# A change to a kernel

A Trainium2 kernel in Tile. Each change is traced through the code before it is run; then its result is given, and at the end why.

## The inputs

From the reference program:

~~~python
D_MODEL = 2048
BATCH = 1
SEQ = 256
DEPTH = 1
N_META = 16
N_HEADS = 16
HEAD_DIM = 128
D_ATTN = N_HEADS * HEAD_DIM
KV_RANK = 256
IDX_HEADS = 8
IDX_DIM = 64
TOPK_MAX = 256
POOL_WINDOWS = (2, 4, 8, 16)
N_POOL_GROUPS = 4
D_POOL = D_MODEL // 2
POOL_GROUP = D_POOL // N_POOL_GROUPS
D_FF = 4 * D_MODEL
Q_BLOCK = 128
EPS = 1e-6
SPLIT_SIZES = (D_ATTN, KV_RANK, IDX_HEADS * IDX_DIM, IDX_DIM, IDX_HEADS, D_POOL, D_MODEL, D_MODEL)
N_IN = sum(SPLIT_SIZES)
kernel_name = "hybrid_dsa_multiscale_pool_gated"
_drawn_inputs = setup_inputs
def setup_inputs(seed: int = 0) -> dict:
    key = jax.random.key(seed)
    ks = jax.random.split(key, 17)
    f32 = jnp.float32
    def nrm(k, shape, fan_in):
        return jax.random.normal(k, shape, f32) * (fan_in ** -0.5)
    def gain(k, shape):
        return 1.0 + 0.02 * jax.random.normal(k, shape, f32)
    return {
        "x": jax.random.normal(ks[0], (BATCH, SEQ, D_MODEL), f32),
        "meta_tokens": jax.random.normal(ks[1], (N_META, D_MODEL), f32),
        "norm_mix_g": gain(ks[2], (DEPTH, D_MODEL)),
        "w_in": nrm(ks[3], (DEPTH, D_MODEL, N_IN), D_MODEL),
        "kv_norm_g": gain(ks[4], (DEPTH, KV_RANK)),
        "idx_k_norm_g": gain(ks[5], (DEPTH, IDX_DIM)),
        "w_uk": nrm(ks[6], (DEPTH, N_HEADS, KV_RANK, HEAD_DIM), KV_RANK),
        "w_uv": nrm(ks[7], (DEPTH, N_HEADS, KV_RANK, HEAD_DIM), KV_RANK),
        "w_attn_o": nrm(ks[8], (DEPTH, D_ATTN, D_MODEL), D_ATTN),
        "w_pool": nrm(ks[9], (DEPTH, N_POOL_GROUPS, POOL_GROUP, POOL_GROUP), POOL_GROUP),
        "pool_scale": gain(ks[10], (DEPTH, D_POOL)),
        "w_pool_o": nrm(ks[11], (DEPTH, D_POOL, D_MODEL), D_POOL),
        "w_out": nrm(ks[12], (DEPTH, D_MODEL, D_MODEL), D_MODEL),
        "norm_mlp_g": gain(ks[13], (DEPTH, D_MODEL)),
        "w_mlp_in": nrm(ks[14], (DEPTH, D_MODEL, D_FF), D_MODEL),
        "w_mlp_out": nrm(ks[15], (DEPTH, D_FF, D_MODEL), D_FF),
        "final_norm_g": gain(ks[16], (D_MODEL,)),
    }
def setup_inputs(seed=0):
    import zlib
    import numpy as np
    out = dict(_drawn_inputs(seed))
    spreads = {}
    factors = {'norm_mix_g': 3.267,
     'kv_norm_g': 8.0,
     'idx_k_norm_g': 4.654,
     'pool_scale': 18.448,
     'norm_mlp_g': 10.769,
     'final_norm_g': 8.441}
    for name, (base, spread) in spreads.items():
        noise = np.random.default_rng([zlib.crc32(name.encode()), seed]).standard_normal(out[name].shape)
        drawn = base * np.exp(spread * noise) if base else spread * noise
        out[name] = __import__('jax').numpy.asarray(drawn.astype(out[name].dtype))
    for name, factor in factors.items():
        out[name] = (out[name] * factor).astype(out[name].dtype)
    return out
~~~

## The kernel

This version passes the check below. Parts that the changes do not touch are left out, as marked.

~~~python
# ... lines 1 to 4 stand in the diff
from concourse.masks import make_identity
from concourse._compat import with_exitstack
F32 = mybir.dt.float32
F32R = mybir.dt.float32r
AF = mybir.ActivationFunctionType
ALU = mybir.AluOpType
AX = mybir.AxisListType
PSUM = bass.MemoryType.PSUM
P = 128
D = 2048
KC = D // P
S = 256
NM = 16
L = S + NM
# ... lines 19 to 22 left out
IDIM = 64
TOPK = L // 4
# ... lines 25 to 27 left out
EPS = 1e-6
WIN = (2, 4, 8, 16)
C_Q = 0
C_KV = D
C_QI = C_KV + R
C_KI = C_QI + IH * IDIM
C_P = C_KI + IDIM + IH
C_GA = C_P + NG * GRP
C_GB = C_GA + D
N0 = NM + P
N1 = L
SC = N0 + N1
NEG = -1.5e38
REPL = -3.0e38
BIG = 3.0e38
NSLOT = 40
NPLAIN = 18
RAW_BUFS = 3
# ... lines 46 to 54 stand in the diff
        self.low = min(self.low, len(self.free))
        return t
    def put(self, t):
        self.free.append(t)
def flat(slot):
    return slot.rearrange("p a b -> p (a b)")
@with_exitstack
def decoder_layer(ctx, tc, x, meta, g_mix, w_in, kv_g, ik_g, w_uk, w_uv, w_ao, w_pool,
                  pool_scale, w_po, w_out, g_mlp, w1, w2, g_fin, out):
    nc = tc.nc
    x, out, w_in, w_ao, w_po, w_out, w1, w2 = x[0], out[0], w_in[0], w_ao[0], w_po[0], w_out[0], w1[0], w2[0]
    w_uk, w_uv, w_pool = w_uk[0], w_uv[0], w_pool[0]
    act = ctx.enter_context(tc.tile_pool(name="act", bufs=1))
# ... lines 68 to 81 stand in the diff
    def mbank():
        return pm.tile([P, 512], F32, tag="m", name="m")
    def split_psum(dst, ps, n, rows=P):
        A.copy(dst[:rows, 0, :n], ps)
        V.tensor_tensor(out=dst[:rows, 1, :n], in0=ps, in1=dst.bitcast(F32)[:rows, 0, :n], op=ALU.subtract)
    def split_sbuf(dst, src, n):
        A.copy(dst[:, 0, :n], src)
        V.tensor_tensor(out=dst[:, 1, :n], in0=src, in1=dst.bitcast(F32)[:, 0, :n], op=ALU.subtract)
    def split_scaled(dst, ps, n, col):
        A.activation(dst[:, 0, :n], ps, AF.Copy, scale=col)
        V.scalar_tensor_tensor(out=dst[:, 1, :n], in0=ps, scalar=col, in1=dst.bitcast(F32)[:, 0, :n],
                               op0=ALU.mult, op1=ALU.subtract)
    def split_stages(dst, src, n):
        return [lambda: A.copy(dst[:, 0, :n], src),
                lambda: V.tensor_tensor(out=dst[:, 1, :n], in0=src, in1=dst.bitcast(F32)[:, 0, :n],
                                        op=ALU.subtract)]
    def pair(ps, dst=None):
        b = evp.tile([P, S], F32, tag="b", bufs=3, name="b")
        t = evp.tile([P, S], F32, tag="t", bufs=5, name="t") if dst is None else dst
        return t, [lambda: A.copy(b, ps[:, 1]),
                   lambda: V.tensor_tensor(out=t, in0=ps[:, 0], in1=b, op=ALU.add)]
    def split_pair(dst, ps):
        t, st = pair(ps)
        return st + split_stages(dst, t, S)
    def wave(jobs):
        for w in range(max(len(st) + j for j, st in enumerate(jobs))):
            for j, st in enumerate(jobs):
                if 0 <= w - j < len(st):
                    st[w - j]()
    def mm3(ps, wh, wl, xh, xl, first, last):
        T.matmul(ps, wh, xh, start=first, stop=False)
# ... lines 113 to 120 stand in the diff
    ms = [plain.get() for _ in range(4)]
    def load_x(dst, s):
        for t in range(2):
# ... lines 124 to 132 stand in the diff
    G.dma_start(out=grow2[16:24, :], in_=gain_rows(pool_scale))
    G.dma_start(out=grow2[24:26, :], in_=gain_rows(kv_g))
    G.dma_start(out=grow2[26:27, 0:IDIM], in_=ik_g)
    G.dma_start(out=grow2[26:27, IDIM:P], in_=ik_g)
    gcol = cst.tile([P, 43], F32, name="gcol")
    units = deque()
    loading = [None]
    blocks = []
    class Block:
# ... lines 142 to 147 stand in the diff
            blocks.append(Block(u, src, shape, mm, pops))
        return blocks[-len(halves)]
    def load_unit(part=None):
        if units:
            if not part:
                u = units.popleft()
                u["raw"] = wraw.tile([P, 2048], F32, tag="raw", name="raw")
                loading[0] = u
            u = loading[0]
            if part is None:
                u["load"](u["raw"])
            else:
                u["load"](u["raw"], (2 * part, 2 * part + 2))
    def convert(i):
        if i >= len(blocks):
# ... lines 163 to 168 left out
    def split_block(b, i):
# ... lines 170 to 178 left out
        else:
            hi = wsp.tile([P, 1024], F32R, tag="hi", name="hi")
            lo = wsp.tile([P, 1024], F32R, tag="lo", name="lo")
            hv = hi[:, 0:a * n].rearrange("p (a n) -> p a n", a=a)
            lv = lo[:, 0:a * n].rearrange("p (a n) -> p a n", a=a)
            if i == 0:
                for kk in range(a):
                    A.copy(hv[:, kk], src[:, kk])
                    V.tensor_tensor(out=lv[:, kk], in0=src[:, kk], in1=hv.bitcast(F32)[:, kk], op=ALU.subtract)
                b.hi, b.lo = hv, lv
                return
            A.copy(hv, src)
            if POOL_FROM <= i < POOL_TO and a == 2:
                for e, kk in ((G, 1), (V, 0)):
                    e.tensor_tensor(out=lv[:, kk], in0=src[:, kk], in1=hv.bitcast(F32)[:, kk], op=ALU.subtract)
# ... lines 194 to 199 stand in the diff
    pools = deque()
    gates = deque()
    pool_a, pool_b = [], []
    def pop_side():
        if pool_b:
            pool_b.pop()()
        if pool_a:
            pool_b.append(pool_a.pop()())
        if side:
            if side[0][1] is None or side[0][1]():
                side.popleft()[0]()
        elif pools:
            pool_a.append(pool_tile(pools.popleft()))
        elif gates and not pool_b:
            sigmoid(gates.popleft())
    def w_unit(w, k0, c0, ncol, mm, last=False):
        def load(raw, ks=(0, 4)):
            a, b = ks
            nc.sync.dma_start(out=raw[:, a * ncol:b * ncol].rearrange("p (k n) -> p k n", n=ncol),
                              in_=w[(k0 + a) * P:(k0 + b) * P, c0:c0 + ncol].rearrange("(k p) n -> p k n", p=P))
# ... lines 220 to 226 stand in the diff
            def go(hi, lo):
                if k == 0:
                    st["ps"] = [gbank() for _ in range(tiles)]
                wides = [wide is not None and wide[j] for j in range(tiles)]
                pss = [st["ps"][j][:, 0:L] if wides[j] else st["ps"][j].rearrange("p (a n) -> p a n", a=2)
                       for j in range(tiles)]
                todo = [(j, kk) for j in range(tiles) for kk in range(2)]
                if k == 0 and lead:
                    todo.sort(key=lambda jk: jk[1])
                for j, kk in todo:
                    ps = pss[j]
                    xt, o = rhs(k + kk)
                    wh, wl = hi[:, kk, j * P:(j + 1) * P], lo[:, kk, j * P:(j + 1) * P]
                    f, l = k + kk == 0, k + kk == nk - 1
                    if wides[j]:
                        mm3(ps, wh, wl, xt[:, 0, :], xt[:, 1, :], f, l)
                    else:
# ... lines 244 to 250 stand in the diff
            b = w_unit(w, 4 * u, c0, ncol, mm, u == nk // 4 - 1)
            first = first or b
        return first
    def slab_n(w, k_base, c0, lhs, nk, done):
        st = {}
        def mm(k):
            kb = k - k_base
            def go(hi, lo):
                if kb == 0:
                    st["ps"] = [gbank() for _ in range(2)]
                for t in range(2):
                    ps = st["ps"][t]
                    for kk in range(2):
                        xh, xl = lhs(kb + kk, t)
                        f, l = kb + kk == 0, kb + kk == nk - 1
                        T.matmul(ps, xh, hi[:, kk], start=f, stop=False)
                        T.matmul(ps, xh, lo[:, kk], start=False, stop=False)
                        T.matmul(ps, xl, hi[:, kk], start=False, stop=l)
                if kb + 2 == nk:
                    wave([done(t, st["ps"][t]) for t in range(2)])
            return go
        first = None
        for u in range(nk // 4):
            b = w_unit(w, k_base + 4 * u, c0, 512, mm, u == nk // 4 - 1)
            first = first or b
        return first
    def slab_last(w, k_base, c0, lhs, nk, done):
        kept = []
        def half_mm(ps, t, i, c=slice(0, 512)):
            hi, lo = ([w[:, c] for w in part] for part in kept[i])
            for kk in range(2):
                xh, xl = lhs(2 * i + kk, t)
# ... lines 283 to 286 left out
        ps = []
        def mm(k):
            i = (k - k_base) // 2
            def go(hi, lo):
                if i == 0:
                    ps.extend(gbank() for _ in range(3))
                kept.append((hi, lo) if isinstance(hi, list) else ([hi[:, 0], hi[:, 1]], [lo[:, 0], lo[:, 1]]))
                half_mm(ps[0], 0, i)
                if i == nk // 2 - 1:
                    done(0, [ps[0][:, 0:256], ps[0][:, 256:512]])
                    for h in range(2):
                        for n in range(nk // 2):
                            half_mm(ps[1 + h][:, 0:256], 1, n, slice(256 * h, 256 * h + 256))
                    done(1, [ps[1][:, 0:256], ps[2][:, 0:256]])
# ... lines 301 to 321 left out
    def push_kv_norm():
        env = {}
# ... lines 324 to 346 left out
        def s4():
            kvf = kvraw["t"]
            for cc in range(2):
                t = slots.get()
                split_sbuf(t, kvf[:, cc, :], L)
                ckv.append(t)
            for k in ("sq", "r"):
                plain.put(env[k])
            plain.put(kvraw["t"])
        for f in (s0, s1, s2, s2b, s2c, s3, s4):
            push(f)
    def done_a2(j, ps):
        if j < 2:
            t = slots.get()
            qi.append(t)
            return split_pair(t, ps)
# ... lines 363 to 369 stand in the diff
        def s1():
            raw = kw["raw"]
            ps = mbank()
            for t in range(2):
                T.transpose(ps[:, t * P:(t + 1) * P], raw[:, 0, NM + t * P:NM + (t + 1) * P], ident)
            for t in range(2):
                A.activation(wn[t], ps[:, t * P + IDIM:t * P + IDIM + IH], AF.Copy, scale=r_w[:, t:t + 1])
            V.tensor_tensor(out=raw[0:IDIM, 1, :], in0=raw[0:IDIM, 0, :], in1=rbc[0:IDIM], op=ALU.mult)
        def s1b():
            env["sq"] = plain.get()
            A.activation(env["sq"][0:IDIM, 0, :], kw["raw"][0:IDIM, 1, :], AF.Square)
        def s2():
            raw = kw["raw"]
            ps = mbank()
            T.matmul(ps[:, 0:L], ones[0:IDIM, :], env["sq"][0:IDIM, 0, :], start=True, stop=True)
# ... lines 385 to 407 left out
        def score(h):
            def go():
                rl = flat(env["rl"][h % 2])
                b = (h % 2) * IDIM
                q, k = qi[h // 2], kw["k"]
                ps = mbank()
                for t, c0, n in ((0, 0, N0), (1, N0, N1)):
                    qh = q[b:b + IDIM, 0, t * P:(t + 1) * P]
                    ql = q[b:b + IDIM, 1, t * P:(t + 1) * P]
                    mm3(ps[:, c0:c0 + n], qh, ql, k[b:b + IDIM, 0, 0:n], k[b:b + IDIM, 1, 0:n], True, True)
                for t, c0, n in ((0, 0, N0), (1, N0, N1)):
                    A.activation(rl[:, c0:c0 + n], ps[:, c0:c0 + n], AF.Relu, scale=r_i[:, t:t + 1])
                if h > 0:
                    acc(h - 1)
            return go
        def acc(h):
# ... lines 424 to 444 left out
        def rnd(r):
            last = (r + 1) * 8 > TOPK
            def go():
                work = flat(env["work"])
                for t in range(2):
                    w0, n = SEC[t]
                    V.max(env["m8"][t], work[:, w0:w0 + n])
                    if last:
                        V.memset(env["m8"][t][:, TOPK % 8:8], BIG)
                        n += 8 - TOPK % 8
                    V.match_replace(work[:, w0:w0 + n], env["m8"][t], work[:, w0:w0 + n], REPL)
# ... lines 456 to 477 left out
    def kv_block(m):
        def load(raw):
            for kind, w in ((0, w_uk), (1, w_uv)):
                nc.sync.dma_start(out=raw[:, kind * 512:(kind + 1) * 512].rearrange("p (a e) -> p a e", e=DH),
                                  in_=w[2 * m:2 * m + 2].rearrange("h (c p) e -> p (h c) e", p=P))
        def go(hi, lo):
            hi = hi.rearrange("p k (h c e) -> p k h c e", h=2, c=2)
            lo = lo.rearrange("p k (h c e) -> p k h c e", h=2, c=2)
# ... lines 486 to 506 left out
        at, pops = KV_AT, 0
# ... lines 508 to 511 left out
    def push_attention():
        env = {}
        def s1(h):
            def go():
# ... lines 516 to 524 left out
                st = stp.tile([P, 8], F32, tag="st", name="st")
# ... lines 526 to 532 left out
        def s1b(h):
            sm, st = env[h]
            f = flat(sm)
            for t, c0, n in ((0, 0, N0), (1, N0, N1)):
                A.activation(f[:, c0:c0 + n], f[:, c0:c0 + n], AF.Exp, bias=st[:, t:t + 1],
                             accum_out=st[:, 2 + t:3 + t])
        def s2(h):
            sm, st = env[h]
# ... lines 541 to 544 left out
        def s3(h):
            def go():
# ... lines 547 to 564 left out
        def s4(h):
            def go():
# ... lines 567 to 585 left out
        def both(f, g):
            def go():
                for h in (f, g):
                    if h is not None:
                        h()
# ... lines 591 to 597 left out
    def done_q(s):
        def go(j, ps):
            t = slots.get()
            def last():
                qT[4 * s + j] = t
            return split_pair(t, ps) + [last]
# ... lines 604 to 612 left out
    def done_ga(s):
        def go(j, ps):
            if j % 2 == 0:
                ga.append(plain.get())
            return scaled_pair(half(ga, 4 * s + j), ps)
# ... lines 618 to 625 left out
    def done_gb(s):
        def go(j, ps):
            if j % 2 == 0:
                bq.append(plain.get())
            b = half(bq, 4 * s + j)
            if s == 3 and j == 3:
                for k in range(KC):
                    slots.put(hT[k])
            if j % 2 == 0:
                return scaled_pair(b, ps)
            return scaled_pair(b, ps) + [lambda t=bq[-1]: gates.append(t)]
# ... lines 637 to 640 left out
    def done_p(s):
        def go(j, ps):
            i = 4 * s + j
            if i % 2 == 0:
                praw.append(plain.get())
            return [scaled(praw[i // 2][:, i % 2, :], ps, L), lambda: pools.append(i)]
        return go
    def pool_tile(i):
        g = i // 2
        p = praw[i // 2][:, i % 2, :]
        tmp = plain.get()
# ... lines 652 to 670 left out
    def pool_blocks():
        def load(raw):
            nc.sync.dma_start(out=raw.rearrange("p (a n) -> p a n", n=GRP),
                              in_=w_pool.rearrange("g (c p) n -> p (g c) n", p=P))
        def mm(hf):
            def go(hi, lo):
                for g in range(2):
                    gg = 2 * hf + g
                    for j in range(2):
                        ps = gbank()[:, 0:S]
                        for c in range(2):
                            y = yT[2 * gg + c]
                            mm3(ps, hi[:, 2 * g + c, j * P:(j + 1) * P], lo[:, 2 * g + c, j * P:(j + 1) * P],
                                y[:, 0, 0:S], y[:, 1, 0:S], c == 0, c == 1)
                        t = slots.get()
                        split_scaled(t, ps, S, gcol[:, 32 + 2 * gg + j:33 + 2 * gg + j])
                        bp.append(t)
                    for c in range(2):
                        slots.put(yT.pop(2 * gg + c))
# ... lines 690 to 692 left out
        add_unit(load, [(src(hf), (4, GRP), mm(hf), 0) for hf in range(2)])
# ... lines 694 to 696 left out
    def done_e(s):
        def go(j, ps):
            b = half(bq, 4 * s + j)
            if s == 3 and j == 3:
                for t in bp:
                    slots.put(t)
            t, st = pair(ps)
            return st + [lambda: V.tensor_tensor(out=b, in0=t, in1=b, op=ALU.mult)]
# ... lines 705 to 708 left out
    def done_d(s):
        def go(j, ps):
            i = 4 * s + j
            g, b = half(ga, i), half(bq, i)
            t = slots.get()
            a, st = pair(ps)
            def last():
                mg.append(t)
                if i % 2:
                    plain.put(ga[i // 2])
                    plain.put(bq[i // 2])
                if i == KC - 1:
                    for h in range(H):
                        slots.put(oT[h])
            return st + [lambda: V.tensor_tensor(out=a, in0=a, in1=g, op=ALU.mult),
                         lambda: V.tensor_tensor(out=a, in0=a, in1=b, op=ALU.add)] + split_stages(t, a, S) + [last]
        return go
    hr = [[None] * 4 for _ in range(2)]
    ss = cst.tile([P, 2, 5], F32, name="ss")
    V.memset(ss, 0.0)
# ... lines 729 to 735 stand in the diff
                G.dma_start(out=flat(hr[t][s])[:, 0:512], in_=x[t * P:(t + 1) * P, s * 512:(s + 1) * 512])
    def lhs_mg(k, t):
        return mg[k][:, 0, t * P:(t + 1) * P], mg[k][:, 1, t * P:(t + 1) * P]
    def square_piece(t, s):
# ... lines 740 to 748 stand in the diff
            def last():
                push(lambda: square_piece(t, s))
                if t == 1:
                    for c in range(4):
                        push(lambda c=c: h2_chunk(4 * s + c))
                    if s == 3:
                        push(norm2_stat)
                        for m in mg:
                            slots.put(m)
            return [lambda: V.tensor_tensor(out=f, in0=ps, in1=f, op=ALU.add), last]
        return go
    def h2_chunk(c):
        s, cc = c // 4, c % 4
        ps = mbank()
        for t in range(2):
            T.transpose(ps[:, t * P:(t + 1) * P], flat(hr[t][s])[:, cc * P:(cc + 1) * P], ident)
# ... lines 765 to 810 stand in the diff
            t = plain.get()
# ... lines 812 to 845 stand in the diff
    for s in range(3):
        slab_t(w_in, C_Q + s * 512, 4, rhs_h, done=done_q(s))
    for s in range(4):
        slab_t(w_in, C_GA + s * 512, 4, rhs_h, done=done_ga(s))
        if s == 1:
            slab_t(w_in, C_Q + 3 * 512, 4, rhs_h, done=done_q(3))
    for s in range(2):
        slab_t(w_in, C_P + s * 512, 4, rhs_h, done=done_p(s), wide=(1, 1, 1, 1))
    for s in range(4):
        slab_t(w_in, C_GB + s * 512, 4, rhs_h, done=done_gb(s))
    for m in range(H // 2):
        kv_block(m)
    pool_blocks()
    for s in range(4):
        b = slab_t(w_po, s * 512, 4, rhs_bp, nk=8, done=done_e(s))
        if s == 0:
            b.pre = close_gates
    for s in range(4):
        slab_t(w_ao, s * 512, 4, rhs_o, done=done_d(s))
    for s in range(4):
        b = slab_n(w_out, 0, s * 512, lhs_mg, KC, done_out(s))
        if s == 0:
            b.pre = reload_x
    for gi in range(4):
        n = len(blocks)
        mlp_group(gi)
        if gi == 3:
            blocks[n].pre = load_gf
    for b in blocks:
        if all(u is not b.unit for u in units):
            units.append(b.unit)
    rcol = cst.tile([P, 3], F32, name="rcol")
# ... lines 878 to 886 stand in the diff
        A.copy(gcol[:, 16:43], ps[:, 0:27])
    def stat(s, t, on_act):
        rows = NM if t == 2 else P
        src = flat(ms[s] if t == 2 else xs[t][s])[0:rows, 0:512]
        j = plain.get()
        if on_act:
            A.activation(flat(j)[0:rows, 0:512], src, AF.Square, accum_out=sm1[0:rows, t, s:s + 1])
        else:
            V.tensor_tensor_reduce(out=flat(j)[0:rows, 0:512], in0=src, in1=src, scale=1.0, scalar=0.0,
                                   op0=ALU.mult, op1=ALU.add, accum_out=sm1[0:rows, t, s:s + 1])
        plain.put(j)
    def norm1_stat():
        V.tensor_reduce(rcol, sm1, axis=AX.X, op=ALU.add)
        V.tensor_scalar(rcol, rcol, 1.0 / D, EPS, op0=ALU.mult, op1=ALU.add)
# ... lines 901 to 910 left out
        for dst, c in ((r_q, DH), (r_i, IDIM), (r_w, IH)):
            V.tensor_scalar_mul(dst, rcol[:, 0:2], c ** -0.5)
    def norm1_rows():
        ps = mbank()
# ... lines 915 to 921 left out
        ps = mbank()
# ... lines 923 to 936 left out
    ps = mbank()
# ... lines 938 to 940 left out
        chunk_in(c)
    convert(0)
    for c in range(2, 4):
        chunk_in(c)
    convert(1)
    order = [(s, t) for s in range(4) for t in (0, 1)] + [(s, 2) for s in range(4)]
    for i in range(0, 12, 2):
        push(lambda i=i: (stat(*order[i], True), stat(*order[i + 1], i >= 8)))
    push(norm1_stat)
    push(gains2)
    push(norm1_recip)
    push(lambda: None)
    push(norm1_rows)
# ... lines 954 to 959 stand in the diff
            convert(i + 3)
        if i > 0:
            for _ in range(b.pops):
                pop_side()
        b.mm(b.hi, b.lo)
        if b.split_late:
            convert(i + 3)
        if i < 6:
            chunk_in(2 * i + 4)
            chunk_in(2 * i + 5)
            convert(i + 2)
_INS = ['x', 'meta_tokens', 'norm_mix_g', 'w_in', 'kv_norm_g', 'idx_k_norm_g', 'w_uk', 'w_uv', 'w_attn_o',
        'w_pool', 'pool_scale', 'w_pool_o', 'w_out', 'norm_mlp_g', 'w_mlp_in', 'w_mlp_out', 'final_norm_g']
_OUTS = [((1, 256, 2048), 'float32')]
def kernel(**inputs):
# ... lines 975 to 980 left out
    arrays, args = {}, []
    for name in _INS:
        a = _np.ascontiguousarray(inputs[name])
        arrays[f"in_{name}_dram"] = a
        args.append(nc.dram_tensor(f"in_{name}_dram", a.shape, _mybir.dt.from_np(a.dtype), kind="ExternalInput").ap())
    for i, (shape, dtype) in enumerate(_OUTS):
        dt = _mybir.dt.from_np(_np.dtype(dtype))
        args.append(nc.dram_tensor(f"out_{i}_dram", shape, dt, kind="ExternalOutput").ap())
# ... lines 989 to 992 left out
~~~

## The check

Each version is built for the chip and then run in the instruction-level simulator with its race detector on. The run must end, and the outputs must be finite and agree with the reference within bounds. A version can fail by a data race, a semaphore race, a deadlock, NaN or inf, wrong values, a read of memory that it has not written, or a refusal by the build. The simulator fills memory that was never written with NaN and refuses most reads of bytes that still belong to an earlier tile. Tile gives a tile its slot at its first write; tiles of one tag take their slots in the order in which the code first writes them, while other ready work may be reordered; a deadlock over slots is found when the kernel is built.

## Change 1, to the kernel above

~~~diff
--- before.py
+++ after.py
@@ -1,4 +1,5 @@
-from collections import deque
+from contextlib import ExitStack
+from collections import defaultdict, deque
 import concourse.bass as bass
 import concourse.tile as tile
 from concourse import mybir
@@ -46,9 +47,12 @@
 KV_AT = 51
 WARM = 9
 POOL_FROM, POOL_TO = 20, 112
+NWORK = 20
+SUMS = (1, 3, 5, 6)
+WALK = ((0, 1, 2, 3, 4, 5, 6, 7), (1, 0, 3, 2, 5, 4, 6, 7))
 class Slots:
-    def __init__(self, pool, n, dtype, name):
-        self.free = deque(pool.tile([P, 2, L], dtype, name=f"{name}{i}") for i in range(n))
+    def __init__(self, pool, n, dtype, name, w=L):
+        self.free = deque(pool.tile([P, 2, w], dtype, name=f"{name}{i}") for i in range(n))
         self.low = n
     def get(self):
         t = self.free.popleft()
@@ -68,14 +72,17 @@
     cst = ctx.enter_context(tc.tile_pool(name="cst", bufs=1))
     wraw = ctx.enter_context(tc.tile_pool(name="wraw", bufs=RAW_BUFS))
     wsp = ctx.enter_context(tc.tile_pool(name="wsp", bufs=4))
-    ptp = ctx.enter_context(tc.tile_pool(name="ptp", bufs=2))
     evp = ctx.enter_context(tc.tile_pool(name="evp", bufs=1))
     stp = ctx.enter_context(tc.tile_pool(name="stp", bufs=4))
+    early = ExitStack()
+    ptp = early.enter_context(tc.tile_pool(name="ptp", bufs=2))
+    fpl = early.enter_context(tc.tile_pool(name="fpl", bufs=1))
+    ecst = early.enter_context(tc.tile_pool(name="ecst", bufs=1))
     pg = ctx.enter_context(tc.tile_pool(name="pg", bufs=5, space=PSUM))
     pm = ctx.enter_context(tc.tile_pool(name="pm", bufs=3, space=PSUM))
     ctx.enter_context(tc.manual_schedule())
     slots = Slots(act, NSLOT, F32R, "r")
-    plain = Slots(act, NPLAIN, F32, "f")
+    plain = Slots(fpl, NPLAIN, F32, "f")
     V, A, T, G = nc.vector, nc.scalar, nc.tensor, nc.gpsimd
     def gbank():
         return pg.tile([P, 512], F32, tag="g", name="g")
@@ -113,8 +120,8 @@
         T.matmul(ps, wh, xl, start=False, stop=False)
         T.matmul(ps, wl, xh, start=False, stop=last)
     ident = cst.tile([P, P], F32, name="ident")
-    dup = cst.tile([IDIM, P], F32, name="dup")
-    ones = cst.tile([P, P], F32, name="ones")
+    dup = ecst.tile([IDIM, P], F32, name="dup")
+    ones = ecst.tile([P, P], F32, name="ones")
     V.memset(ones, 1.0)
     make_identity(nc, ident)
     xs = [[plain.get() for _ in range(4)] for _ in range(2)]
@@ -124,9 +131,9 @@
             nc.sync.dma_start(out=flat(dst[t][s])[:, 0:512], in_=x[t * P:(t + 1) * P, s * 512:(s + 1) * 512])
     def gain_rows(g):
         return g.rearrange("o (c p) -> (o c) p", p=P)
-    grow = cst.tile([KC, P], F32, name="grow")
+    grow = ecst.tile([KC, P], F32, name="grow")
     A.dma_start(out=grow, in_=gain_rows(g_mix))
-    grow2 = cst.tile([27, P], F32, name="grow2")
+    grow2 = ecst.tile([27, P], F32, name="grow2")
     for s in range(4):
         G.dma_start(out=flat(ms[s])[0:NM, 0:512], in_=meta[:, s * 512:(s + 1) * 512])
     G.dma_start(out=grow2[0:16, :], in_=gain_rows(g_mlp))
@@ -142,6 +149,7 @@
         def __init__(self, unit, src, shape, mm, pops=1, pre=None):
             self.unit, self.src, self.shape, self.mm, self.pops, self.pre = unit, src, shape, mm, pops, pre
             self.split_late = self.keep = False
+            self.sums = self.extra = None
     def add_unit(load, halves):
         u = {"load": load, "left": len(halves)}
         for src, shape, mm, pops in halves:
@@ -194,6 +202,8 @@
             else:
                 V.tensor_tensor(out=lv, in0=src, in1=hv.bitcast(F32), op=ALU.subtract)
             b.hi, b.lo = hv, lv
+            if b.extra is not None:
+                b.extra()
     side = deque()
     def push(fn, ready=None):
         side.append((fn, ready))
@@ -220,7 +230,7 @@
         def src(hf):
             return lambda raw: raw[:, 2 * hf * ncol:2 * (hf + 1) * ncol].rearrange("p (k n) -> p k n", k=2)
         return add_unit(load, [(src(hf), (2, ncol), mm(k0 + 2 * hf), 0 if last and hf else 1) for hf in range(2)])
-    def slab_t(w, c0, tiles, rhs, nk=KC, done=None, wide=None, lead=False):
+    def slab_t(w, c0, tiles, rhs, nk=KC, done=None, wide=None, lead=False, more=None):
         ncol = tiles * P
         st = {}
         def mm(k):
@@ -244,7 +254,8 @@
                         T.matmul(ps, wh, xt[:, :, o:o + S], start=f, stop=False)
                         T.matmul(ps[:, 0], wl, xt[:, 0, o:o + S], start=False, stop=l)
                 if k + 2 == nk:
-                    wave([done(j, pss[j]) for j in range(tiles)])
+                    jobs = [done(j, pss[j]) for j in range(tiles)]
+                    wave(jobs + (more() if more else []))
             return go
         first = None
         for u in range(nk // 4):
@@ -363,7 +374,7 @@
         kw["raw"] = plain.get()
         push_index()
         return [lambda: A.copy(kw["raw"][:, 0, :], ps)]
-    bias = cst.tile([P, SC], F32, name="bias")
+    bias = ecst.tile([P, SC], F32, name="bias")
     SEC = ((0, N0), (N0 + 4, N1))
     def push_index():
         env = {}
@@ -729,7 +740,12 @@
     ssum = cst.tile([P, 2], F32, name="ssum")
     rstd = cst.tile([P, 2], F32, name="rstd")
     h2 = [None] * KC
+    late = {}
     def reload_x():
+        nonlocal plain
+        early.close()
+        late["pool"] = ctx.enter_context(tc.tile_pool(name="late", bufs=1, reuse_waits="tile"))
+        plain = Slots(late["pool"], NWORK, F32, "w", S)
         for s in range(4):
             for t in range(2):
                 hr[t][s] = plain.get()
@@ -740,9 +756,10 @@
         j = plain.get()
         A.activation(flat(j)[:, 0:512], flat(hr[t][s])[:, 0:512], AF.Square, accum_out=ss[:, t, s:s + 1])
         plain.put(j)
-    def mean_sq(t=slice(0, 2)):
-        V.tensor_reduce(ssum[:, t], ss[:, t], axis=AX.X, op=ALU.add)
-        V.tensor_scalar(ssum[:, t], ssum[:, t], 1.0 / D, EPS, op0=ALU.mult, op1=ALU.add)
+    def mean_sq(t=slice(0, 2), dst=None):
+        dst = ssum if dst is None else dst
+        V.tensor_reduce(dst[:, t], ss[:, t], axis=AX.X, op=ALU.add)
+        V.tensor_scalar(dst[:, t], dst[:, t], 1.0 / D, EPS, op0=ALU.mult, op1=ALU.add)
     def done_out(s):
         def go(t, ps):
             f = flat(hr[t][s])[:, 0:512]
@@ -765,46 +782,246 @@
         h2[c] = slots.get()
         split_scaled(h2[c], ps[:, 0:S], S, gcol[:, 16 + c:17 + c])
     r2sq = cst.tile([P, 2], F32, name="r2sq")
+    msq = cst.tile([P, 2], F32, name="msq")
     def norm2_stat():
-        mean_sq()
-        V.reciprocal(r2sq, ssum)
+        mean_sq(dst=msq)
+        V.reciprocal(r2sq, msq)
+        for s in range(4):
+            for t in range(2):
+                push(lambda s=s, t=t: scale_up(t, s))
+    def scale_up(t, s):
+        r = hr[t][s]
+        c = ("12", "11", "22", "21")[2 * t + s % 2]
+        acc[s // 2, c] = r
+        A.activation(flat(r)[:, 0:512], flat(r)[:, 0:512], AF.Copy, scale=msq[:, t:t + 1])
     def rhs_h2(k):
         return h2[k], 0
+    hooks = defaultdict(list)
+    acc = {}
+    hc = hr
+    CROSS = {"11": (0, 1), "12": (0, 0), "21": (1, 1), "22": (1, 0)}
+    def at(i, fn, *args):
+        hooks[i].append(lambda: fn(*args))
+    def mm_n(ps, xh, xl, wh, wl, first, last):
+        T.matmul(ps, xh, wh, start=first, stop=False)
+        T.matmul(ps, xh, wl, start=False, stop=False)
+        T.matmul(ps, xl, wh, start=False, stop=last)
+    def sums_tile(tag):
+        return late["pool"].tile([P, 1024], F32, tag=tag, name=tag)
+    def mix_unit(k0, c0, summed, mms):
+        def load(raw):
+            nc.sync.dma_start(out=raw.rearrange("p (k n) -> p k n", n=1024),
+                              in_=w2[k0 * P:(k0 + 2) * P, c0:c0 + 1024].rearrange("(k p) n -> p k n", p=P))
+        def two(v):
+            return v.rearrange("p (k n) -> p k n", k=2)
+        if not summed:
+            add_unit(load, [(lambda raw, kk=kk: two(raw[:, kk * 1024:(kk + 1) * 1024]), (2, 512), mms[kk], 0)
+                            for kk in range(2)])
+            return
+        tt = {}
+        add_unit(load, [(lambda raw: two(tt["a"]), (2, 512), mms[0], 0),
+                        (lambda raw: two(tt["b"]), (2, 512), mms[1], 0),
+                        (lambda raw: two(raw[:, 512:1536]), (2, 512), mms[2], 0)])
+        ba, bb, bc = blocks[-3:]
+        def sums_a():
+            raw = ba.unit["raw"]
+            tt["a"] = sums_tile("ta")
+            V.tensor_tensor(out=two(tt["a"]), in0=two(raw[:, 512:1536]),
+                            in1=raw[:, 0:512].unsqueeze(1).to_broadcast([P, 2, 512]), op=ALU.add)
+        def sums_b():
+            raw = ba.unit["raw"]
+            tt["b"] = sums_tile("tb")
+            V.tensor_tensor(out=tt["b"][:, 0:512], in0=tt["a"][:, 0:512], in1=raw[:, 1024:1536], op=ALU.add)
+            V.tensor_tensor(out=tt["b"][:, 512:1024], in0=tt["b"][:, 0:512], in1=raw[:, 1536:2048], op=ALU.add)
+        def extra():
+            raw = bc.unit["raw"]
+            bc.hi2 = late["pool"].tile([P, 512], F32R, tag="xh", name="xh")
+            bc.lo2 = late["pool"].tile([P, 512], F32R, tag="xl", name="xl")
+            A.copy(bc.hi2, raw[:, 1536:2048])
+            V.tensor_tensor(out=bc.lo2, in0=raw[:, 1536:2048], in1=bc.hi2.bitcast(F32), op=ALU.subtract)
+        ba.sums, bb.sums, bc.extra = sums_a, sums_b, extra
+        mms[3].append(bc)
+    def mix_group(gi, n, hid, comb, bank):
+        walk = WALK[n]
+        final = (gi, n) in ((2, 1), (3, 0))
+        f = len(blocks)
+        last_s = max(x for x in range(8) if walk[x] in SUMS)
+        first_s = min(x for x in range(8) if walk[x] in SUMS)
+        first_c = min(x for x in range(8) if walk[x] not in SUMS)
+        starts = []
+        def part(c, t, i):
+            return hid[c][:, i, t * P:(t + 1) * P]
+        def a(c, t):
+            return part(c, t, 0), part(c, t, 1)
+        def c_mm(p, kk, x):
+            def go(hi, lo):
+                for c in ("22", "21", "12", "11"):
+                    t, h = CROSS[c]
+                    mm_n(bank[c], *a(2 * p + kk, t), hi[:, h], lo[:, h], kk == 0 and x == (first_c if c == "22" else 0), x == 7 and kk == 1)
+            return go
+        def s_mm(p, x):
+            own = []
+            ka, kb = 2 * p, 2 * p + 1
+            fr, la = x == first_s, x == last_s
+            def cb(i):
+                v = comb[p][i // 2]
+                return v[:, 0, (i % 2) * P:(i % 2 + 1) * P], v[:, 1, (i % 2) * P:(i % 2 + 1) * P]
+            def go_a(hi, lo):
+                mm_n(bank["5"], *cb(1), hi[:, 0], lo[:, 0], fr, la)
+                mm_n(bank["7"], *cb(0), hi[:, 1], lo[:, 1], fr, la)
+            def go_b(hi, lo):
+                mm_n(bank["6"], *cb(2), hi[:, 0], lo[:, 0], fr, la)
+                mm_n(bank["21"], *a(kb, 1), hi[:, 1], lo[:, 1], x == 0, False)
+            def go_c(hi, lo):
+                mm_n(bank["1"], *a(ka, 0), hi[:, 0], lo[:, 0], fr, la)
+                mm_n(bank["12"], *cb(3), hi[:, 1], lo[:, 1], x == 0, False)
+                mm_n(bank["11"], *a(kb, 0), own[0].hi2, own[0].lo2, x == 0, False)
+            return [go_a, go_b, go_c, own]
+        for x, p in enumerate(walk):
+            starts.append(len(blocks))
+            if p in SUMS:
+                mix_unit(gi * KC + 2 * p, n * 1024, True, s_mm(p, x))
+            else:
+                mix_unit(gi * KC + 2 * p, n * 1024, False, [c_mm(p, kk, x) for kk in range(2)])
+        e = len(blocks)
+        def drain(c):
+            first = gi == 0 and c not in CROSS
+            r = plain.get()
+            if first:
+                acc[n, c] = r
+            A.copy(flat(r)[:, 0:512], bank[c])
+            if not first:
+                d = flat(acc[n, c])[:, 0:512]
+                G.dma_start(out=d, in_=flat(r)[:, 0:512], accum_op=ALU.add)
+                plain.put(r)
+        if n == 0:
+            def get_c():
+                bank["22"] = gbank()
+                for c in ("21", "12", "11"):
+                    bank[c] = mbank()
+            def get_p():
+                for c in ("5", "7", "6", "1"):
+                    bank[c] = gbank()
+            at(f - 3, get_c)
+            at(f, get_p)
+        ls = starts[last_s]
+        if not final:
+            for i, c in ((ls + 2, "5"), (ls + 2, "7"), (ls + 3, "6"), (ls + 4, "1"), (e, "22"), (e, "21"),
+                         (e, "12"), (e, "11")):
+                at(i, drain, c)
+        else:
+            env = {}
+            def tmp(k):
+                env[k] = plain.get()
+                return flat(env[k])[:, 0:512]
+            def add(dst, ps, o, op=ALU.add):
+                V.tensor_tensor(out=dst, in0=ps, in1=o, op=op)
+            def v(k):
+                return flat(env[k])[:, 0:512]
+            def f1():
+                A.copy(tmp("p1"), bank["1"])
+                add(tmp("u"), bank["6"], v("p1"), ALU.subtract)
+                add(tmp("q"), bank["7"], v("u"))
+            def f2():
+                add(v("u"), bank["5"], v("u"))
+                add(tmp("w"), bank["5"], v("q"))
+                for c, k in (("22", "w"), ("21", "q"), ("12", "u"), ("11", "p1")):
+                    d = flat(acc[n, c])[:, 0:512]
+                    add(d, d, v(k), ALU.subtract if c == "21" else ALU.add)
+                    plain.put(env.pop(k))
+            def out(c):
+                t, h = CROSS[c]
+                d = flat(acc[n, c])[:, 0:512]
+                add(d, bank[c], d)
+                if gi == 3:
+                    push(lambda: final_pre(t, 2 * n + h))
+            at(ls + 3, f1)
+            at(ls + 4, f2)
+            for c in ("22", "21", "12", "11"):
+                at(e, out, c)
+    def join(n):
+        def v(c):
+            return flat(acc[n, c])[:, 0:512]
+        for d, c, op in (("6", "1", ALU.subtract), ("7", "6", ALU.add), ("6", "5", ALU.add), ("5", "7", ALU.add),
+                         ("12", "6", ALU.add), ("21", "7", ALU.subtract), ("22", "5", ALU.add), ("11", "1", ALU.add)):
+            push(lambda d=d, c=c, op=op: V.tensor_tensor(out=v(d), in0=v(d), in1=v(c), op=op))
+        def done():
+            for c in ("6", "7", "5", "1"):
+                plain.put(acc.pop((n, c)))
+        push(done)
     def mlp_group(gi):
         hid = []
+        comb = {}
+        us = {}
         def done_1(s):
-            def go(j, ps):
+            sp = [p for p in (2 * s, 2 * s + 1) if p in SUMS]
+            def stages(j, ps):
+                c = 4 * s + j
                 t = slots.get()
                 hid.append(t)
-                u, st = pair(ps)
+                dst = None
+                if c // 2 in sp:
+                    if c % 2 == 0:
+                        us[c // 2] = late["pool"].tile([P, 512], F32, tag="us", name="us")
+                    dst = us[c // 2][:, (c % 2) * S:(c % 2 + 1) * S]
+                u, st = pair(ps, dst)
                 def last():
                     if gi == 3 and len(hid) == KC and j == 3:
                         for c in range(KC):
                             slots.put(h2[c])
                 return st + [lambda: V.scalar_tensor_tensor(out=u, in0=u, scalar=0.0, in1=u, op0=ALU.max,
                                                             op1=ALU.mult)] + split_stages(t, u, S) + [last]
-            return go
+            def combs(p):
+                u = us[p]
+                cs = late["pool"].tile([P, 512], F32, tag="cs", name="cs")
+                comb[p] = [slots.get(), slots.get()]
+                u4 = u.rearrange("p (a n) -> p a n", n=P)
+                c4 = cs.rearrange("p (a n) -> p a n", n=P)
+                tt = V.tensor_tensor
+                return [lambda: None, lambda: None,
+                        lambda: tt(out=c4[:, 0:2], in0=u4[:, 1:2].to_broadcast([P, 2, P]), in1=u4[:, 0:4:3],
+                                   op=ALU.subtract),
+                        lambda: tt(out=c4[:, 2], in0=u4[:, 0], in1=c4[:, 1], op=ALU.subtract),
+                        lambda: tt(out=c4[:, 3], in0=u4[:, 2], in1=c4[:, 2], op=ALU.subtract)] + \
+                    split_stages(comb[p][0], cs[:, 0:S], S) + split_stages(comb[p][1], cs[:, S:2 * S], S)
+            def go(j, ps):
+                if j < 3:
+                    return stages(j, ps)
+                st = stages(j, ps)
+                return st
+            return go, sp, combs
         def lhs_hid(k, t):
             return hid[k][:, 0, t * P:(t + 1) * P], hid[k][:, 1, t * P:(t + 1) * P]
         def done_2(s):
             def go(t, ps):
-                f = flat(hr[t][s])[:, 0:512]
-                def last():
-                    if s == 3 and t == 1:
-                        for m in hid:
-                            slots.put(m)
-                    if gi == 3:
-                        push(lambda: final_pre(t, s))
-                return [lambda: V.scalar_tensor_tensor(out=f, in0=ps, scalar=r2sq[:, t:t + 1], in1=f,
-                                                       op0=ALU.mult, op1=ALU.add), last]
+                f = flat(hc[t][s])[:, 0:512]
+                return [lambda: V.tensor_tensor(out=f, in0=ps, in1=f, op=ALU.add),
+                        lambda: push(lambda: final_pre(t, s))]
             return go
+        if gi in (2, 3):
+            at(len(blocks) + 3, join, 3 - gi)
         for s in range(4):
-            slab_t(w1, gi * D + s * 512, 4, rhs_h2, done=done_1(s))
-        for s in range(4):
-            if gi < 3 or s < 3:
-                slab_n(w2, gi * KC, s * 512, lhs_hid, KC, done_2(s))
-            else:
-                slab_last(w2, gi * KC, s * 512, lhs_hid, KC, final)
+            done, sp, combs = done_1(s)
+            slab_t(w1, gi * D + s * 512, 4, rhs_h2, done=done, more=lambda sp=sp, combs=combs: [combs(p) for p in sp])
+        bank = {}
+        mix_group(gi, 0, hid, comb, bank)
+        if gi < 3:
+            mix_group(gi, 1, hid, comb, bank)
+            def free():
+                for m in hid:
+                    slots.put(m)
+                for v in comb.values():
+                    for m in v:
+                        slots.put(m)
+            at(len(blocks), free)
+        else:
+            def free():
+                for v in comb.values():
+                    for m in v:
+                        slots.put(m)
+            at(len(blocks), free)
+            slab_n(w2, gi * KC, 1024, lhs_hid, KC, done_2(2))
+            slab_last(w2, gi * KC, 1536, lhs_hid, KC, final)
     gf = []
     def load_gf():
         for s in range(4):
@@ -812,34 +1029,38 @@
             G.dma_start(out=flat(t)[:, 0:512],
                         in_=g_fin[s * 512:(s + 1) * 512].partition_broadcast(P))
             gf.append(t)
-        A.activation(rstd, ssum, AF.Sqrt)
+        A.activation(rstd, msq, AF.Sqrt)
     def final_pre(t, s):
-        square_piece(t, s)
-        f = flat(hr[t][s])[:, 0:512]
-        V.tensor_tensor(out=f, in0=f, in1=flat(gf[s])[:, 0:512], op=ALU.mult)
+        f = flat(hc[t][s])[:, 0:512]
+        j = plain.get()
+        A.activation(flat(j)[:, 0:512], f, AF.Square, scale=r2sq[:, t:t + 1], accum_out=ss[:, t, s:s + 1])
+        plain.put(j)
+        V.scalar_tensor_tensor(out=f, in0=f, scalar=r2sq[:, t:t + 1], in1=flat(gf[s])[:, 0:512],
+                               op0=ALU.mult, op1=ALU.mult)
     def final(t, ps):
-        f = flat(hr[t][3])
+        f = flat(hc[t][3])
         o = plain.get()
         j = plain.get()
         g = flat(gf[3])
         cols = (slice(0, 256), slice(256, 512))
         for i, c in enumerate(cols):
-            V.scalar_tensor_tensor(out=f[:, c], in0=ps[i], scalar=r2sq[:, t:t + 1], in1=f[:, c],
-                                   op0=ALU.mult, op1=ALU.add)
-            A.activation(flat(j)[:, c], f[:, c], AF.Square, accum_out=ss[:, t, 3 + i:4 + i])
-        V.tensor_tensor(out=flat(o)[:, cols[0]], in0=f[:, cols[0]], in1=g[:, cols[0]], op=ALU.mult)
+            V.tensor_tensor(out=f[:, c], in0=ps[i], in1=f[:, c], op=ALU.add)
+            A.activation(flat(j)[:, c], f[:, c], AF.Square, scale=r2sq[:, t:t + 1], accum_out=ss[:, t, 3 + i:4 + i])
+        V.scalar_tensor_tensor(out=flat(o)[:, cols[0]], in0=f[:, cols[0]], scalar=r2sq[:, t:t + 1],
+                               in1=g[:, cols[0]], op0=ALU.mult, op1=ALU.mult)
         mean_sq(slice(t, t + 1))
         A.activation(rstd[:, t:t + 1], ssum[:, t:t + 1], AF.Sqrt)
-        V.tensor_tensor(out=flat(o)[:, cols[1]], in0=f[:, cols[1]], in1=g[:, cols[1]], op=ALU.mult)
+        V.scalar_tensor_tensor(out=flat(o)[:, cols[1]], in0=f[:, cols[1]], scalar=r2sq[:, t:t + 1],
+                               in1=g[:, cols[1]], op0=ALU.mult, op1=ALU.mult)
         V.reciprocal(rstd[:, t:t + 1], rstd[:, t:t + 1])
         for s in range(4):
-            f = flat(o if s == 3 else hr[t][s])[:, 0:512]
+            f = flat(o if s == 3 else hc[t][s])[:, 0:512]
             if s == 1:
                 A.activation(f, f, AF.Copy, scale=rstd[:, t:t + 1])
             else:
                 V.tensor_scalar_mul(f, f, rstd[:, t:t + 1])
         for s in range(4):
-            f = flat(o if s == 3 else hr[t][s])[:, 0:512]
+            f = flat(o if s == 3 else hc[t][s])[:, 0:512]
             nc.sync.dma_start(out=out[t * P:(t + 1) * P, s * 512:(s + 1) * 512], in_=f)
     slab_t(w_in, C_KV, 4, rhs_h, done=done_a1, wide=(1, 1, 0, 0), lead=True)
     slab_t(w_in, C_QI + 256, 3, rhs_h, done=done_a2, wide=(0, 0, 1))
@@ -878,9 +1099,9 @@
     r_q = cst.tile([P, 2], F32, name="r_q")
     r_i = cst.tile([P, 2], F32, name="r_i")
     r_w = cst.tile([P, 2], F32, name="r_w")
-    rbc = cst.tile([P, L], F32, name="rbc")
+    rbc = ecst.tile([P, L], F32, name="rbc")
     sm1 = cst.tile([P, 3, 4], F32, name="sm1")
-    diag = cst.tile([P, 2, P], F32, name="diag")
+    diag = ecst.tile([P, 2, P], F32, name="diag")
     def gains2():
         ps = mbank()
         T.transpose(ps[:, 0:27], grow2, ident[0:27, 0:27])
@@ -954,6 +1175,10 @@
     for i, b in enumerate(blocks):
         if b.pre is not None:
             b.pre()
+        for fn in hooks.pop(i, ()):
+            fn()
+        if i + 4 < len(blocks) and blocks[i + 4].sums is not None:
+            blocks[i + 4].sums()
         if i == 6:
             convert(8)
         if i >= 6 and not b.split_late:
~~~

### Trace

1. Hunks in order.
- Imports, constants: `ExitStack`, `defaultdict`, `NWORK`, `SUMS`, `WALK`; `Slots` gains a width.
- Pools: `ptp`, `fpl` (the 18 `plain` tiles) and `ecst` (`dup`, `ones`, `grow`, `grow2`, `bias`, `rbc`, `diag`) move under `early`.
- `Block.sums`, `Block.extra`; `slab_t` gains `more`.
- `reload_x` closes `early`, opens `late`, and makes 20 tiles [P,2,256].
- `mean_sq`, `msq`, `scale_up`: the residual is multiplied by the mean square.
- `mix_unit`, `mix_group`, `join`: seven-product block multiply for w2; tags ta, tb, xh, xl, 5 g banks, 3 m banks.
- `mlp_group`: tags us, cs and 8 `comb` slots; `final_pre` and `final` scale by `r2sq`.
- Main loop: hooks, and `sums` four blocks ahead.

2. Algebra. Take A11=a(ka,0), A12=a(kb,0), A21=a(ka,1), A22=a(kb,1). `CROSS` makes column 1 h=1, so B11=raw[512:1024], B12=raw[0:512], B21=raw[1536:2048], B22=raw[1024:1536]. `combs` gives c0=A21-A11, c1=A21-A22 (`0:4:3` selects 0 and 3), c2=A11-c1, c3=A12-c2. ta=(B11+B12, B22+B12); tb=(B11+B12+B22, that+B21). With U=P6-P1, U+P5=A11B12+A11B22-A21B22+A22B22; adding c3·B22 leaves A11B12+A12B22. U+P7=-A21B11+A22(B11+B12+B22); A22·tb1 minus it is A21B11+A22B21. Adding P5 to U+P7 gives A21B12+A22B22. P1+A12B21 is C11. `join` and `f1`/`f2` apply exactly these signs, with `subtract` only for "21" and for 6-1.

3. Accumulation flags. Walk 0 begins with p=0, plain: all four cross banks start at x=0, kk=0. p=1 at x=1 starts 5, 7, 6, 1 and adds to 21, 12, 11 with start False. Walk 1 begins with p=1: `x == 0` starts 21, 12, 11, and "22" starts at `first_c`=1. Both walks end in p=7, where stop is set for the cross banks. The Trainium skill's PSUM page says the first matmul's flag clears the whole bank's bits; each output here owns a bank, so no group clears another's.

4. Drains. In both walks last_s=6, so ls, ls+1, ls+2 are the last sum blocks and e=ls+5. 5 and 7 end at ls and are read at ls+2; 6 ends at ls+1 and is read at ls+3; 1 ends at ls+2 and is read at ls+4. In the final form `f1` at ls+3 reads 1, 6, 7 and `f2` at ls+4 reads 5. Cross banks are read at e, before block e's matmuls. Each V instruction has one PSUM input.

5. Bank count. `get_c` at f-3 makes the fifth g tile and three m tiles; `get_p` at f makes four more g. The w1 slab's four g banks are evacuated at f-1. First writes run 22, 5, 7, 6, 1 and 21, 12, 11, matching allocation order. The residual work on `side` needing `mbank` is popped within the first seven w1 blocks, long before f-3.

6. Scaling. At the end of w_out, `side` holds two squares, chunks 12..15 and `norm2_stat`; h2[12] is needed at w1 block 6, by which time seven pops have run. `norm2_stat` then pushes eight `scale_up`, each after the transposes that read `hr`, and all pop by about block 16. The first drain comes after block 32, so every `acc[n, cross]` exists and is scaled. Names match: t=0, s even is "12", CROSS (0,0). `final_pre` squares f·r2sq, and `ss` column 4 is still 0 when `msq` is formed.

7. Joins. gi=2 joins n=1 after gi 0 and 1, and (2,1) is final; gi=3 joins n=0 after gi 0..2, and (3,0) is final. For gi=3 columns 1024 up go through `slab_n` and `slab_last`. Each column half gets all four groups. The accumulating DMA's source and target are Tile tiles, so the next writer waits on it; it is issued from G, where the skill's DMA page places accumulation.

8. Work slots. Residual 8, product sums 8, a drain temporary 1: 17 of 20. At gi=2 final: 12 plus p1, u, q, w = 16. At gi=3 `gf` first gives 16, join(0) frees 4, then four temporaries: 16.

9. F32R slots. h2 16, hid 16, comb 2 for each of p=1,3,5,6: exactly 40 = `NSLOT`. `mg` is put back before w1, and `free` at the next group's first block precedes its first `get`. The returns of earlier attention slots are partly in omitted lines; the printed ones (hT, bp, yT, mg, oT) come back.

10. Wave. Job j's square runs at w=j+2, so j=3 at w=5. Comb job 4 has two empty stages and first reads `us` at w=6. `us` and `cs` are reused only one slab later.

11. Raw and sums. `sums_a` runs at block ba-4, one step before its conversion. Units 5 and 6 adjoin in walk 0, say at a and a+3. The new ta is written at i=a-1; the old one was last read at i=a-3 by `convert(a)`. tb: new at a, old read at a-2. `extra` reads raw inside the last third's split.

12. Can xh and xl, one slot each, lock? For adjoining units bc'=bc+3, and at i=bc `convert(bc')` writes the new xh before `go_c` of bc reads the old one in code order. The A copy then waits for that matmul. The matmul needs hi, lo, hi2 converted at bc-3 and banks already free; nothing it needs lies behind the copy on A or V. T has its own queue, so it proceeds and releases the slot. The dependence runs one way and forms no cycle, though it asks the builder to place the matmul past a blocked write.

13. Pool swap. At `reload_x` the w_ao wave has put back `ga` and `bq`; `ident` and `gcol` are in `cst`. No later printed code uses `ecst`, `ptp` or the old `plain` tiles.

14. Space in bytes: act 40·2176=87040, wraw 24576, wsp 32768, evp b and t 8192: 152576. Late: 40960+8192+4096+4096=57344. Sum 209920 against about 212,800, leaving about 2,900 for `cst` and `stp`: ident 512, gcol 172, and small columns, about 1.3 KB as printed. It fits; tiles in omitted lines cannot be added.

15. Forecast: the algebra, flags, drains and slot counts close. The riskiest new access is the single-slot xh rewrite at adjoining sum units, closed by `go_c` depending only on work already issued. Tight space and the exact 40 slots remain the doubts.

Verdict before the run: it passes the check (chance of passing: 66 in 100).

### Result

The version passed the check.

## Why change 1 passed

A near version read memory that it had not written, or went out of bounds:

~~~text
RuntimeError: Attempt to read data for sbuf tensor ssum_174 (id: 74) accessed memory that's uninitialized
~~~

From that version to this one:

~~~diff
--- before.py
+++ after.py
@@ -1030,5 +1030,5 @@
                         in_=g_fin[s * 512:(s + 1) * 512].partition_broadcast(P))
             gf.append(t)
-        A.activation(rstd, ssum, AF.Sqrt)
+        A.activation(rstd, msq, AF.Sqrt)
     def final_pre(t, s):
         f = flat(hc[t][s])[:, 0:512]
~~~

The version holds because the early square root in `load_gf` now reads a tile that has been written. Before the change, `norm2_stat` called `mean_sq()`, which filled `ssum`, and `A.activation(rstd, ssum, AF.Sqrt)` read it later. The change redirects that result with `mean_sq(dst=msq)`. After that, the only remaining writer of `ssum` is `mean_sq(slice(t, t + 1))` in `final`. `load_gf` is the `pre` of the first block of group 3, so it runs before any `final`.

The near version kept `ssum` in that line, and its message names `ssum_174` as uninitialized. The passing version reads `msq`. `norm2_stat` writes `msq` in the first w1 blocks of group 0, and only reads of it follow.

The rule is the stated check: a version can fail by a read of memory that it has not written, and this activation's read of `ssum` was refused. The value itself is not used, since `final` rewrites each column of `rstd` from `ssum` before scaling with it. The early call likely serves only to bring in the Sqrt table. What the near version would do on a chip is not run.

The trace in hindsight. The forecast was right, but no step closed the decisive read. Step 6 follows `msq` into `scale_up`, and step 8 reaches `gf`, yet none asks who writes the operand of the square root in `load_gf` once `mean_sq` has a new destination. The counts recompute: 40 F32R slots, 17 and 16 work tiles, and 209920 bytes against about 212,800. Step 12 left open whether the builder accepts the single `xh` slot; the build and run settle that, as they do the tight space in step 14. Steps 9 and 14 rested partly on left-out lines. Step 7's claim that the next writer waits on the accumulating DMA relied on Tile's tracking, and the race detector raised nothing.

To carry over. When a helper gains a destination argument and a caller moves its result to a new tile, list every remaining read of the old tile, including one whose value is never used, and check that a write still comes before it.
